# A change to a kernel

A Trainium2 kernel in raw Bass. Each change is traced through the code before it is run; then its result is given, and at the end why.

## The inputs

From the reference program:

~~~python
D_MODEL = 1024
BATCH = 1
SEQ = 256
DEPTH = 2
CHUNK = 64
Q_BLOCK = 128
EPS = 1e-6
NEG = -1e30
T5_BUCKETS = 32
T5_MAX_DIST = 128
MLA_HEADS = 8
MLA_NOPE = 64
MLA_ROPE = 32
MLA_V = 64
MLA_QK = MLA_NOPE + MLA_ROPE
MLA_Q_RANK = 384
MLA_KV_RANK = 256
ROPE_THETA = 10000.0
SWA_HEADS = 8
SWA_KV_HEADS = 2
SWA_GROUP = SWA_HEADS // SWA_KV_HEADS
SWA_HEAD_DIM = 64
SWA_WINDOW = 128
SWA_BAND = SWA_WINDOW // CHUNK
CA_HEADS = 16
CA_HEAD_DIM = 64
CA_LEFT_CHUNKS = 8
CA_REL_PAST = 256
CA_REL_SIZE = CA_REL_PAST + CHUNK
PEER_HEADS = 8
PEER_N_KEYS = 128
PEER_N_EXPERTS = PEER_N_KEYS * PEER_N_KEYS
PEER_HALF = 128
PEER_TOPK = 16
PEER_TOKEN_BLOCK = 128
MLA_IN = MLA_Q_RANK + MLA_KV_RANK + MLA_ROPE
SWA_IN = (SWA_HEADS + 2 * SWA_KV_HEADS) * SWA_HEAD_DIM
EVEN_IN = MLA_IN + SWA_IN
EVEN_MIX = MLA_HEADS * MLA_V + SWA_HEADS * SWA_HEAD_DIM
ODD_IN = 3 * CA_HEADS * CA_HEAD_DIM
ODD_MIX = CA_HEADS * CA_HEAD_DIM
N_EVEN = (DEPTH + 1) // 2
N_ODD = DEPTH // 2
def setup_inputs(seed: int = 0) -> dict:
    key = jax.random.key(seed)
    ks = iter(jax.random.split(key, 32))
    nrm = lambda shape, s: jax.random.normal(next(ks), shape, jnp.float32) * s
    gain = lambda shape: 1.0 + 0.02 * jax.random.normal(next(ks), shape, jnp.float32)
    return {
        "x": nrm((BATCH, SEQ, D_MODEL), 1.0),
        "t5_bias": nrm((T5_BUCKETS, SWA_HEADS), 0.5),
        "norm_mix": gain((DEPTH, D_MODEL)),
        "norm_ffn": gain((DEPTH, D_MODEL)),
        "ev_w_in": nrm((N_EVEN, D_MODEL, EVEN_IN), D_MODEL ** -0.5),
        "ev_w_out": nrm((N_EVEN, EVEN_MIX, D_MODEL), 0.5 * EVEN_MIX ** -0.5),
        "mla_g_cq": gain((N_EVEN, MLA_Q_RANK)),
        "mla_w_uq": nrm((N_EVEN, MLA_Q_RANK, MLA_HEADS, MLA_QK), MLA_Q_RANK ** -0.5),
        "mla_g_ckv": gain((N_EVEN, MLA_KV_RANK)),
        "mla_w_ukv": nrm((N_EVEN, MLA_KV_RANK, MLA_HEADS, MLA_NOPE + MLA_V), MLA_KV_RANK ** -0.5),
        "mla_g_q": gain((N_EVEN, MLA_QK)),
        "mla_g_k": gain((N_EVEN, MLA_QK)),
        "swa_g_q": gain((N_EVEN, SWA_HEAD_DIM)),
        "swa_g_k": gain((N_EVEN, SWA_HEAD_DIM)),
        "swa_sinks": nrm((N_EVEN, SWA_HEADS), 0.5),
        "od_w_in": nrm((N_ODD, D_MODEL, ODD_IN), D_MODEL ** -0.5),
        "od_w_out": nrm((N_ODD, ODD_MIX, D_MODEL), 0.5 * ODD_MIX ** -0.5),
        "ca_g_q": gain((N_ODD, CA_HEAD_DIM)),
        "ca_g_k": gain((N_ODD, CA_HEAD_DIM)),
        "ca_rel_bias": nrm((N_ODD, CA_HEADS, CA_REL_SIZE), 0.5),
        "peer_w_query": nrm((DEPTH, D_MODEL, PEER_HEADS, 2, PEER_HALF), D_MODEL ** -0.5),
        "peer_sub_keys": nrm((DEPTH, PEER_HEADS, 2, PEER_N_KEYS, PEER_HALF), PEER_HALF ** -0.5),
        "peer_u": nrm((DEPTH, PEER_N_EXPERTS, D_MODEL), D_MODEL ** -0.5),
        "peer_v": nrm((DEPTH, PEER_N_EXPERTS, D_MODEL), PEER_HEADS ** -0.5),
    }
def setup_inputs(seed=0):
    import zlib
    import numpy as np
    out = dict(_drawn_inputs(seed))
    spreads = {}
    factors = {'norm_mix': 2.95,
     'mla_g_cq': 4.515,
     'mla_g_ckv': 3.985,
     'mla_g_q': 4.513,
     'mla_g_k': 4.277,
     'swa_g_q': 4.339,
     'swa_g_k': 4.568,
     'swa_sinks': 7.803,
     'ca_g_q': 8.0,
     'ca_g_k': 8.0}
    for name, (base, spread) in spreads.items():
        noise = np.random.default_rng([zlib.crc32(name.encode()), seed]).standard_normal(out[name].shape)
        drawn = base * np.exp(spread * noise) if base else spread * noise
        out[name] = __import__('jax').numpy.asarray(drawn.astype(out[name].dtype))
    for name, factor in factors.items():
        out[name] = (out[name] * factor).astype(out[name].dtype)
    return out
~~~

## The kernel

This version passes the check below. Parts that the changes do not touch are left out, as marked.

~~~python
import concourse.bass as bass
import numpy as np
from concourse import mybir
from concourse.alu_op_type import AluOpType as ALU
from contextlib import ExitStack
F32 = mybir.dt.float32
F32R = mybir.dt.float32r
BF16 = mybir.dt.bfloat16
U32 = mybir.dt.uint32
ACT = mybir.ActivationFunctionType
AX = mybir.AxisListType
P = 128
D = 1024
T = 256
B = T // P
DC = D // P
DEPTH = 2
CHUNK = 64
EPS = 1e-6
BIG_NEG = -1e30
MLA_H, MLA_NOPE, MLA_ROPE, MLA_V = 8, 64, 32, 64
MLA_QK = MLA_NOPE + MLA_ROPE
QR, KVR = 384, 256
LAT = QR + KVR
SWA_H, SWA_KV, HD = 8, 2, 64
# ... lines 26 to 30 left out
REL = 320
# ... lines 32 to 35 left out
R = 4
# ... lines 37 to 39 left out
WIN = {0: 12, 1: 24}
# ... lines 41 to 48 left out
C_COS, C_SIN, C_IOTA, C_IDENT, C_HALF, C_END = 0, 32, 64, 192, 320, 384
G_MIX, G_FFN, G_CQ, G_CKV, G_SQ, G_SK, G_CAQ, G_CAK, G_MQ, G_MK, G_END = 0, 16, 32, 35, 37, 38, 39, 40, 41, 42, 43
# ... lines 51 to 69 left out
def trunk(nc, io, out, t5_scratch):
    ctx = ExitStack()
    with ctx:
        def sb(name, shape, dt=F32):
            return ctx.enter_context(nc.sbuf_tensor(name, shape, dt))
        def sb_shared(name, shape, twin, twin_shape, twin_dt):
            tensor = sb(name, shape, F32 if twin_dt is F32R else F32R)
            place = nc.sbuf_base - 4 * int(np.prod(shape[1:]))
            return tensor, nc.alloc_sbuf_tensor_at(twin, twin_shape, twin_dt, offset=place)
        def sem(name):
            return ctx.enter_context(nc.semaphore(name))
        x = sb("x", [P, B, D])
        big = sb("big", [P, NK * T])
        ring, w_lo = sb_shared("ring", [P, R, 1024], "w_lo", [P, R, 1024], F32R)
        w_hi = sb("w_hi", [P, R, 1024], F32R)
        h_hi, factor_l = sb_shared("h_hi", [P, DC, T], "factor_l", [P, 2, 8, P], F32)
        h_lo, factor_r = sb_shared("h_lo", [P, DC, T], "factor_r", [P, 2, 8, P], F32)
        g_hi = sb("g_hi", [P, 2, T], F32R)
        g_lo = sb("g_lo", [P, 2, T], F32R)
        const = sb("const", [P, C_END])
        gain = sb("gain", [P, G_END])
        grow = sb("grow", [P, 2 * MLA_QK])
        nsink = sb("nsink", [P, SWA_H])
        onehot = sb("onehot", [P, 2, 2, P, 8], BF16)
        iota8 = sb("iota8", [P, P, 8], BF16)
        sel = sb("sel", [P, 3, B, SLOTS])
        gateT = sb("gateT", [P, T])
        indexT = sb("indexT", [P, 2, T], BF16)
# ... lines 98 to 103 stand in the diff
        iota = const[:, C_IOTA:C_IDENT]
        ident = const[:, C_IDENT:C_HALF]
        def view(at, size, parts=P):
            return big[0:parts, at:at + size]
        ring_full = [sem(f"ring_full{i}") for i in range(R)]
        hi_ready = sem("hi_ready")
# ... lines 110 to 116 stand in the diff
        table_in = sem("table_in")
        table_spread = sem("table_spread")
        table_made = sem("table_made")
        table_copied = sem("table_copied")
        table_stored = sem("table_stored")
        out_stored = sem("out_stored")
        S = {(la, n): sem(f"{n}_{la}") for la in range(DEPTH) for n in (
            "squares", "meansq", "invrms", "normed", "transposed", "gained", "split_hi", "split_lo",
            "bias_clear", "bias_in", "bias_neg", "proj_ready", "qk_turned", "qk_ready", "scores",
# ... lines 126 to 128 left out
            "g_used", "gated_hi", "gated_lo", "x_done")}
        S0 = {n: sem(n) for n in ("lat_sq", "lat_ms", "lat_rstd", "lat_normed", "lat_turned",
# ... lines 131 to 135 left out
        head_ms, head_rstd, head_normed = (sem(n) for n in ("head_ms", "head_rstd", "head_normed"))
        counts = {}
        def link(eng, s, ins):
            counts[s.name] = counts.get(s.name, 0) + 1
            ins.then_inc(s, 1)
            eng.wait_ge(s, counts[s.name])
# ... lines 142 to 149 left out
        def load(sp, layer, name, i):
            k = STREAM[layer, name] + i
            w = width(layer, name)
            if k >= R:
                sp.wait_ge(used, k - R + 1)
            sp.dma_start(ring[:, k % R, 0:w], source(layer, name, i)).then_inc(ring_full[k % R], 16)
        def load_loop(sp, layer, name):
            k0 = STREAM[layer, name]
            with sp.Fori(0, NK // R) as g:
                for j in range(R):
                    src = source(layer, name, g * R + j)
                    freed = g * R + (k0 + j - R + 1)
                    lower_first(sp, src.offset * 4, freed)
                    sp.wait_ge(used, freed)
                    sp.dma_start(ring[:, (k0 + j) % R, :], src).then_inc(ring_full[(k0 + j) % R], 16)
        def split_hi(act, k0, i, w=1024):
# ... lines 166 to 168 left out
            nc.scalar.activation(w_hi[:, slot, 0:w], ring[:, slot, 0:w], ACT.Copy).then_inc(hi_ready, 1)
        def split_lo(dve, k0, i, w=1024):
            g, j = i if isinstance(i, tuple) else (i // R, i % R)
            slot = (k0 + j) % R
            dve.wait_ge(hi_ready, g * R + (k0 + j + 1))
            nc.vector.tensor_tensor(w_lo[:, slot, 0:w], ring[:, slot, 0:w],
                                    w_hi[:, slot, 0:w].bitcast(F32), ALU.subtract).then_inc(lo_ready, 1)
# ... lines 176 to 179 left out
        def acts(c, b):
            return h_hi[:, c, b * P:(b + 1) * P], h_lo[:, c, b * P:(b + 1) * P]
        def acts_wide(c):
            return h_hi[:, c, :], h_lo[:, c, :]
        def weights(k, a, n):
            return w_hi[:, k % R, a:a + n], w_lo[:, k % R, a:a + n]
        def acc_bank(b, n):
            return 4 + 2 * b + n
        def norm_base(which):
            return 2 if which else 0
# ... lines 190 to 235 stand in the diff
                    view(4096 + q * 512, 512).rearrange("p (c t) -> p c t", c=4),
# ... lines 237 to 256 stand in the diff
        PROJ = 0
        KV = PROJ + B * EVEN_IN
        QK = KV + B * 1024
        LATN = QK
        SWAN = QK + B * 16 * MLA_QK
        SWAD = SWAN + B * 10 * HD
        QKT = SWAD + B * 4 * HD
# ... lines 264 to 272 left out
        OQK = 0
# ... lines 274 to 276 left out
        OP = OBIAS + 16 * 3 * P
        OSQ = OP
# ... lines 279 to 290 left out
        oqk = view(OQK, B * 2048).rearrange("p (b n) -> p b n", b=B)
# ... lines 292 to 297 left out
        t5_rows = view(T5_AT + SWA_H + REL + SWA_H * CHUNK, SWA_H * REL, CHUNK).rearrange("p (h j) -> p h j", h=SWA_H)
# ... lines 299 to 306 left out
        def bias_tile(la, b, heads=None):
# ... lines 308 to 310 left out
        def bias_dmas(sp, la):
            h = SWA_H if la == 0 else CA_H
            table = t5_scratch if la == 0 else io["rel"]
            for c in range(T // CHUNK):
                first = max(0, c - 2) if la == 0 else 0
                keys = (c + 1 - first) * CHUNK
                q0 = (c % 2) * CHUNK
                src = bass.AP(tensor=table.tensor, offset=REL0 - (c - first) * CHUNK,
                              ap=[[h * REL - 1, CHUNK], [REL, h], [1, keys]])
                sp.dma_start(bias_tile(la, c // 2)[q0:q0 + CHUNK, :, first * CHUNK:(c + 1) * CHUNK],
                             src).then_inc(S[la, "bias_in"], 16)
# ... lines 322 to 360 left out
        def heads_pe(pe, la):
            pe.wait_ge(S[la, "qk_ready"], 8)
# ... lines 363 to 389 left out
        def heads_dve(dve, la):
            dve.wait_ge(S[la, "bias_neg"], 1)
            for i in range(CA_H + 1):
                if i < CA_H:
# ... lines 394 to 398 left out
                    for b in range(B):
                        nc.vector.tensor_tensor_reduce(
                            out=hd.p[b], in0=hd.scores[b], in1=hd.bias[b], scale=1.0,
                            scalar=hd.sink if hd.sink is not None else 3e38, op0=ALU.add, op1=ALU.min,
                            accum_out=hd.nmax[b]).then_inc(S[la, "biased"], 1)
                if i >= 1:
# ... lines 405 to 408 left out
                    for b in range(B):
                        nc.vector.tensor_scalar(hd.p[b], hd.p[b], hd.inv[b], None,
                                                ALU.mult).then_inc(S[la, "p_normed"], 1)
            for q in range(4):
                dve.wait_ge(S[la, "split_hi"], 4 + q + 1)
                at = (slice(None), slice(2 * q, 2 * q + 2))
                nc.vector.tensor_tensor(h_lo[at], ps[:, 4 + q, :].rearrange("p (c t) -> p c t", c=2),
                                        h_hi[at].bitcast(F32), ALU.subtract).then_inc(S[la, "split_lo"], 1)
        def heads_act(act, la):
            for i in range(CA_H + 2):
                if i < CA_H:
                    hd = Head(la, i)
                    for b in range(B):
                        act.wait_ge(S[la, "biased"], 2 * i + b + 1)
                        nc.scalar.activation(hd.p_sink[b], hd.p_sink[b], ACT.Exp, bias=hd.nmax[b], scale=-1.0,
                                             accum_out=hd.sum[b]).then_inc(S[la, "exped"], 1)
                if i >= 2:
# ... lines 426 to 428 left out
                    if j >= 2:
                        act.wait_ge(S[la, "heads_done"], j - 1)
                    nc.scalar.activation(hd.pT, hd.turned, ACT.Copy).then_inc(S[la, "p_ready"], 1)
            for q in range(4):
                act.wait_ge(S[la, "heads_done"], 4 * (q + 1))
# ... lines 434 to 444 stand in the diff
                    pe.wait_ge(S[la, "proj_ready"], 2 * (n - 1))
                for c2 in range(2):
                    for b in range(B):
                        m = product(ps[:, 4 + 2 * (n % 2) + b, 0:w], acts(2 * cc + c2, b),
                                    weights(k0 + i, c2 * w, w), start=cc == 0 and c2 == 0,
                                    stop=cc == per - 1 and c2 == 1)
                m.then_inc(used, 1)
        def wide_pe(pe, la, name, n_chunks, w, acts_at=0, bank0=4):
            k0 = STREAM[la, name]
            for c in range(n_chunks):
                pe.wait_ge(lo_ready, k0 + c + 1)
                for b in range(B):
                    for n in range(2):
                        m = product(ps[:, bank0 + 2 * b + n, 0:w], acts(acts_at + c, b),
                                    weights(k0 + c, n * w, w), start=c == 0, stop=c == n_chunks - 1)
                m.then_inc(used, 1)
        def even_act(act):
            la = 0
# ... lines 463 to 472 stand in the diff
                if i == 5:
                    copy_group(0)
                if i == 9:
                    copy_group(1)
                    nc.scalar.activation(sq_lat, proj[:, :, 0:SWA_COL], ACT.Square).then_inc(S0["lat_sq"], 1)
            split_hi(act, kuq, 0, 768)
            split_hi(act, kuq, 1, 768)
            copy_group(2)
            split_hi(act, kuq, 2, 768)
            for q in range(3):
                act.wait_ge(S0["lat_gained"], q + 1)
                nc.scalar.activation(lat_piece(q, h_hi), lat_piece(q, latg), ACT.Copy).then_inc(S0["lat_hi"], 1)
            nc.scalar.activation(sq_swa, proj[:, :, SWA_COL:SWA_V_COL], ACT.Square).then_inc(S0["swa_sq"], 1)
            split_hi(act, kukv, 0)
            split_hi(act, kukv, 1)
            act.wait_ge(used, kuq + 3)
            for b in range(B):
                for n in range(2):
                    nc.scalar.activation(view(QK + b * 1536 + n * 384, 384), ps[:, 4 + 2 * b + n, 0:384],
                                         ACT.Copy).then_inc(S0["q_out"], 1)
            act.wait_ge(S0["q_out"], 4)
            act.wait_ge(S0["swa_ms"], 1)
            nc.scalar.activation(sq_q, q_heads, ACT.Square).then_inc(S0["q_sq"], 1)
# ... lines 496 to 498 left out
            for b in range(B):
                for n in range(2):
                    nc.scalar.activation(kv[:, b, n * 512:(n + 1) * 512], ps[:, 2 * b + n, :],
                                         ACT.Copy).then_inc(S0["kv_out"], 1)
            act.wait_ge(S0["kv_out"], 4)
            nc.scalar.activation(sq_k, k_nope, ACT.Square).then_inc(S0["k_sq"], 1)
            for q in range(3):
                act.wait_ge(S0["swa_turned"], q + 1)
                dst, g, pairs = ((sqT[:, :, q * P:(q + 1) * P], G_SQ, 4) if q < 2 else (skT, G_SK, 2))
                nc.scalar.activation(dst, ps[:, 4 + q, :].rearrange("p (r t) -> p r t", r=pairs), ACT.Copy,
                                     scale=gain[:, g:g + 1]).then_inc(S0["swa_ready"], 1)
# ... lines 510 to 515 left out
        sq_q = view(ESQ, B * 8 * MLA_QK).rearrange("p (b h d) -> p b h d", b=B, d=MLA_QK)
# ... lines 517 to 524 left out
        TURNS = [(0, 0, 7), (0, 4, 4), (1, 0, 5), (1, 4, 6), (0, 8, 0), (0, 12, 1), (1, 8, 2), (1, 12, 3)]
        def copy_turned(eng, where, g):
            b, r, bank = TURNS[g]
            eng.wait_ge(S[0, "qk_turned"], g + 1)
            dst = qkT[:, r:r + 4, b * P:(b + 1) * P]
            src = ps[0:MLA_QK, bank, :].rearrange("p (r t) -> p r t", r=4)
            c = G_MQ if g < 4 else G_MK
            if where is nc.scalar:
                nc.scalar.activation(dst, src, ACT.Copy, scale=gain[0:MLA_QK, c:c + 1]
                                     ).then_inc(S[0, "qk_ready"], 1)
            else:
# ... lines 536 to 542 stand in the diff
                for n, (part, angle) in enumerate(((0, cos), (1, sin), (0, sin), (1, cos))):
                    nc.gpsimd.tensor_tensor(tables[:, s, n], angle,
                                            g4[:, s, part].unsqueeze(1).to_broadcast([P, B, 16]),
                                            ALU.mult).then_inc(S0["rope_tables"], 1)
        def even_pool(pool):
            pool.wait_ge(S0["rope_tables"], 8)
            pool.wait_ge(S[0, "proj_ready"], 4)
            x1, x2 = proj[:, :, LAT:LAT + 16], proj[:, :, LAT + 16:SWA_COL]
            tmp = [view(KROPE + B * MLA_ROPE + n * 32, 32).rearrange("p (b f) -> p b f", b=B) for n in range(4)]
            for n, v in enumerate((x1, x2, x1, x2)):
                nc.gpsimd.tensor_tensor(tmp[n], v, tables[:, 1, n], ALU.mult).then_inc(S0["k_roped"], 1)
            pool.wait_ge(S0["k_roped"], 4)
            nc.gpsimd.tensor_tensor(krope[:, :, 0:16], tmp[0], tmp[1], ALU.subtract).then_inc(S0["k_roped"], 1)
            nc.gpsimd.tensor_tensor(krope[:, :, 16:], tmp[2], tmp[3], ALU.add).then_inc(S0["k_roped"], 1)
            for name, at, n in (("lat", LAT_MS, 3), ("swa", SWA_MS, 10), ("q", Q_MS, 8), ("k", K_MS, 8)):
                pool.wait_ge(S0[name + "_ms"], 1)
                nc.gpsimd.tensor_tensor(rstd[:, at:at + B * n], stat[:, at:at + B * n],
                                        const[:, C_HALF:C_HALF + B * n], ALU.pow).then_inc(S0[name + "_rstd"], 1)
        def even_dve(dve):
            k0, kuq, kukv, kout = (STREAM[0, n] for n in ("in", "uq", "ukv", "out"))
            for i in range(R, WIN[0]):
# ... lines 564 to 577 left out
            for b in range(B):
                nc.vector.tensor_scalar(latn[:, b, 0:QR], proj[:, b, 0:QR], rs[:, b, 0:1], None, ALU.mult)
                nc.vector.tensor_scalar(latn[:, b, QR:LAT], proj[:, b, QR:LAT], rs[:, b, 1:2], None,
                                        ALU.mult).then_inc(S0["lat_normed"], 1)
            split_lo(dve, kuq, 1, 768)
            for q in range(3):
                dve.wait_ge(S0["lat_turned"], q + 1)
                if q == 2:
                    nc.vector.tensor_scalar(latg[:, 4, :], ps[:, 2, 0:T], gain[:, G_CQ + 4:G_CQ + 5],
                                            None, ALU.mult).then_inc(S0["lat_gained"], 1)
                else:
                    nc.vector.tensor_tensor(
                        lat_piece(q, latg), ps[:, q, :].rearrange("p (c t) -> p c t", c=4),
                        gain[:, G_CQ:G_CQ + 4].unsqueeze(2).to_broadcast([P, 4, P]),
                        ALU.mult).then_inc(S0["lat_gained"], 1)
# ... lines 593 to 602 left out
            nc.vector.tensor_scalar(ms, ms, 1.0 / HD, EPS, ALU.mult, ALU.add).then_inc(S0["swa_ms"], 1)
# ... lines 604 to 615 left out
            half = MLA_ROPE // 2
# ... lines 617 to 630 left out
            nc.vector.tensor_scalar(ms, ms, 1.0 / MLA_QK, EPS, ALU.mult, ALU.add).then_inc(S0["q_ms"], 1)
            split_lo(dve, kout, 0)
            dve.wait_ge(S0["q_rstd"], 1)
            for b in range(B):
                nc.vector.tensor_tensor(
                    q_heads[:, b], q_heads[:, b], ms_view(Q_MS, 8, rstd)[:, b].unsqueeze(2).to_broadcast(
                        [P, MLA_H, MLA_QK]), ALU.mult).then_inc(S0["q_normed"], 1)
            dve.wait_ge(S0["k_sq"], 1)
            ms = ms_view(K_MS, 8)
            link(dve, dve_link, nc.vector.tensor_reduce(ms, sq_k, AX.X, ALU.add))
            link(dve, dve_link, nc.vector.tensor_scalar(ms, ms, 1.0 / MLA_QK, None, ALU.mult))
            nc.vector.tensor_tensor(ms, ms, ms_view(LAT_MS, 3)[:, :, 2:3].to_broadcast([P, B, 8]),
                                    ALU.add).then_inc(S0["k_ms"], 1)
            dve.wait_ge(S0["k_rstd"], 1)
            dve.wait_ge(S0["k_roped"], 6)
            for b in range(B):
                k_rs = ms_view(K_MS, 8, rstd)[:, b].unsqueeze(2)
                nc.vector.tensor_tensor(qk4[:, b, MLA_H:, 0:MLA_NOPE], k_nope[:, b],
                                        k_rs.to_broadcast([P, MLA_H, MLA_NOPE]), ALU.mult)
                nc.vector.tensor_tensor(qk4[:, b, MLA_H:, MLA_NOPE:],
                                        krope[:, b].unsqueeze(1).to_broadcast([P, MLA_H, MLA_ROPE]),
                                        k_rs.to_broadcast([P, MLA_H, MLA_ROPE]),
                                        ALU.mult).then_inc(S0["k_normed"], 1)
            for g in (5, 7):
                copy_turned(dve, nc.vector, g)
# ... lines 656 to 662 stand in the diff
                    m = nc.tensor.transpose(ps[:, b, c * P:(c + 1) * P], latn[:, b, c * P:(c + 1) * P], ident)
                m.then_inc(S0["lat_turned"], 1)
            for b in range(B):
                m = nc.tensor.transpose(ps[:, 2, b * P:(b + 1) * P], latn[:, b, 4 * P:5 * P], ident)
            m.then_inc(S0["lat_turned"], 1)
# ... lines 668 to 673 left out
            for b in range(B):
                for c in range(4):
                    m = nc.tensor.transpose(ps[:, 4 + b, c * P:(c + 1) * P],
                                            swan[:, b, 2 * c:2 * c + 2, :].rearrange("p h d -> p (h d)"), ident)
                m.then_inc(S0["swa_turned"], 1)
            for g in range(2):
                for b in range(B):
                    m = nc.tensor.transpose(ps[:, 6, g * T + b * P:g * T + (b + 1) * P],
                                            swad[:, b, 2 * g:2 * g + 2, :].rearrange("p h d -> p (h d)"), ident)
            m.then_inc(S0["swa_turned"], 1)
            for g, (b, r0, bank) in enumerate(TURNS):
# ... lines 685 to 691 left out
                for r in range(4):
                    m = nc.tensor.transpose(ps[0:MLA_QK, bank, r * P:(r + 1) * P], qk4[:, b, r0 + r, :], ident)
                m.then_inc(S[0, "qk_turned"], 1)
        def odd_act(act):
            k0 = STREAM[1, "in"]
            for i in range(WIN[1] + 2):
                if R <= i < WIN[1]:
                    split_hi(act, k0, i)
# ... lines 700 to 711 stand in the diff
                                    ALU.pow).then_inc(head_rstd, 1)
        def odd_dve(dve):
            k0 = STREAM[1, "in"]
            for i in range(R, WIN[1]):
                split_lo(dve, k0, i)
                if i >= 6 and i % 4 == 2 and i < 22:
                    n = i // 4 - 1
                    for b in range(B):
                        dve.wait_ge(S[1, "proj_ready"], 2 * n + b + 1)
                        m = nc.vector.tensor_reduce(
                            stat[:, b * 32 + n * 8:b * 32 + n * 8 + 8],
                            view(OSQ + (n * B + b) * 512, 512).rearrange("p (h d) -> p h d", d=HD), AX.X, ALU.add)
                    if n == 3:
# ... lines 725 to 760 stand in the diff
        def out_pe(pe, la):
            pe.wait_ge(S[la, "split_lo"], 8)
            wide_pe(pe, la, "out", 8, 512)
        def out_dve(dve, la):
            for c in range(R, 8):
                split_lo(dve, STREAM[la, "out"], c)
            add_acc(dve, la, STREAM[la, "out"] + 8)
        def add_acc(dve, la, done):
            dve.wait_ge(used, done)
            for b in range(B):
# ... lines 771 to 777 stand in the diff
        SC = TAIL
        CAND = SC + B * 2048
        EQ = CAND + 2048
        TV = EQ + 2048
        TI = TV + 256
# ... lines 783 to 791 left out
        def unit_bank(m):
            return ps[:, m % 2, 0:T]
# ... lines 794 to 866 left out
        def peer_act(act, la):
            norm_act(act, la, 1)
            kq, ku = STREAM[la, "wq"], STREAM[la, "u"]
            for i in range(2 * PH + 2):
# ... lines 871 to 874 left out
                if i >= 2:
                    act.wait_ge(used, kq + i - 1)
                    nc.scalar.activation(qTp[:, i - 2, :], unit_bank(i - 2), ACT.Copy).then_inc(S[la, "unit_out"], 1)
# ... lines 878 to 900 left out
            def factors(g, s):
# ... lines 902 to 904 left out
                nc.scalar.activation(factor_r[:, s], onehot[:, s, 1].rearrange("p i t -> p t i"),
                                     ACT.Copy).then_inc(S[la, "r_ready"], 1)
# ... lines 907 to 915 left out
            def v_group(g):
                for j in range(R):
# ... lines 918 to 921 left out
                    nc.scalar.activation(g_hi[:, j % 2, :], big[:, bass.ds((g * R + j) * T, T)],
                                         ACT.Copy).then_inc(S[la, "gated_hi"], 1)
# ... lines 924 to 926 left out
        def top16(dve, values, vals, idx, n, between):
            for r in range(n):
                last = nc.vector.max(vals(r)[:, 0:8], values(r))
                between()
            link(dve, dve_link, last)
            for r in range(n):
                last = nc.vector.max_index(idx(r)[:, 0:8], vals(r)[:, 0:8], values(r))
                between()
            link(dve, dve_link, last)
            for r in range(n):
                last = nc.vector.match_replace(values(r), vals(r)[:, 0:8], values(r), -3.0e38)
                between()
            link(dve, dve_link, last)
            for r in range(n):
                last = nc.vector.max(vals(r)[:, 8:16], values(r))
                between()
            link(dve, dve_link, last)
            for r in range(n):
                last = nc.vector.max_index(idx(r)[:, 8:16], vals(r)[:, 8:16], values(r))
                between()
            link(dve, dve_link, last)
        def peer_dve(dve, la):
# ... lines 949 to 979 left out
            for b in range(B):
# ... lines 981 to 1006 left out
                last = nc.vector.tensor_tensor(
                    sel[:, 2, b, :].rearrange("p (h k) -> p h k", h=PH), gv,
                    gv[:, :, 0:1].to_broadcast([P, PH, TOPK]), ALU.subtract)
                last.then_inc(S[la, "search_done"], 1)
# ... lines 1011 to 1023 left out
            nc.vector.tensor_tensor(
                gates, gates, small[:, 16:32].rearrange("p (b h) -> p b h", b=B).unsqueeze(3)
                .to_broadcast([P, B, PH, TOPK]), ALU.mult).then_inc(S[la, "gates_ready"], 1)
# ... lines 1027 to 1029 left out
            nc.vector.tensor_copy(gateT[:, :], ps[:, 3, 0:T]).then_inc(S[la, "slots_ready"], 1)
# ... lines 1031 to 1043 left out
            def gate(g, s):
                dve.wait_ge(S[la, "g_ready"], 2 * g + s + 1)
                v = acts_big[:, :, bass.ds(g * 16 + 8 * s, 8)]
                nc.vector.tensor_tensor(
                    v, v, ps[:, 2 * s:2 * s + 2, :].rearrange("p b (t i) -> p i (b t)", t=4),
                    ALU.mult).then_inc(S[la, "g_used"], 1)
# ... lines 1050 to 1071 left out
        def keep_scores(dve, la, q):
            dve.wait_ge(S[la, "score_banks"], q + 1)
            for b in range(B):
                nc.vector.tensor_copy(view(SC + b * 2048 + q * 512, 512),
                                      ps[:, score_bank(4 * q, b), :]).then_inc(S[la, "scores_kept"], 1)
        def clear_masked(pool, la):
            for b in range(B):
                t = bias_tile(la, b)
                nc.gpsimd.memset(t[0:CHUNK, :, (2 * b + 1) * CHUNK:], BIG_NEG).then_inc(S[la, "bias_clear"], 1)
                pool.wait_ge(S[la, "bias_clear"], b + 1)
            if la == 0:
                nc.gpsimd.memset(bias_tile(0, 1)[CHUNK:P, :, 0:CHUNK], BIG_NEG).then_inc(S[la, "bias_clear"], 1)
                pool.wait_ge(S[0, "bias_clear"], 3)
        def negate_bias(pool, la):
            pool.wait_ge(S[la, "bias_in"], 16 * (T // CHUNK))
            n = (SWA_H if la == 0 else CA_H) * 3 * P
            at = view(EBIAS if la == 0 else OBIAS, n)
            nc.gpsimd.tensor_scalar(at, at, -1.0, 0.0, ALU.mult, ALU.add).then_inc(S[la, "bias_neg"], 1)
        def factors_pool(pool, la):
            def factors(g, s):
# ... lines 1092 to 1094 left out
                nc.gpsimd.tensor_tensor(
                    factor_l[:, s], onehot[:, s, 0].rearrange("p i t -> p t i"),
                    gateT[:, bass.ds(g * 16 + 8 * s, 8)].unsqueeze(2).to_broadcast([P, 8, P]),
                    ALU.mult).then_inc(S[la, "l_ready"], 1)
            pool.wait_ge(used, STREAM[la, "v"])
            factors(0, 0)
            factors(0, 1)
            with pool.Fori(1, T // 16) as g:
                factors(g, 0)
                factors(g, 1)
# ... lines 1105 to 1127 stand in the diff
                else:
                    for name, n in (("uq", 3), ("ukv", 2)):
                        for i in range(n):
                            load(sp, 0, name, i)
                for i in range(8):
                    load(sp, la, "out", i)
                for i in range(2 * PH):
                    if i == 4:
                        sp.wait_ge(S[la, "heads_done"], CA_H)
                        sp.dma_start(view(KEYS, 16 * P), io[f"keys{la}"]).then_inc(S[la, "keys_in"], 16)
# ... lines 1138 to 1145 stand in the diff
        def _(pool):
            clear_masked(pool, 0)
            nc.gpsimd.memset(view(MASK, T), 0.0).then_inc(pool_link, 1)
            pool.wait_ge(pool_link, 1)
            nc.gpsimd.memset(view(MASK + T - CHUNK, CHUNK, CHUNK), -BIG_NEG).then_inc(pool_link, 1)
# ... lines 1151 to 1157 left out
            norm_pool(pool, 1, 0)
            clear_masked(pool, 1)
            odd_pool(pool)
            negate_bias(pool, 1)
            norm_pool(pool, 1, 1)
# ... lines 1163 to 1169 stand in the diff
                if h >= 4:
# ... lines 1171 to 1176 stand in the diff
            out_pe(pe, 0)
            peer_pe(pe, 0)
            norm_pe(pe, 1, 0)
            odd_pe(pe)
            heads_pe(pe, 1)
# ... lines 1182 to 1184 left out
        def _(act):
            norm_act(act, 0, 0)
            even_act(act)
            heads_act(act, 0)
            out_act(act, 0)
# ... lines 1190 to 1217 stand in the diff
            peer_dve(dve, 0)
            norm_dve(dve, 1, 0)
            odd_dve(dve)
            heads_dve(dve, 1)
            out_dve(dve, 1)
            peer_dve(dve, 1)
def kernel(x, t5_bias, norm_mix, norm_ffn, ev_w_in, ev_w_out, mla_g_cq, mla_w_uq, mla_g_ckv, mla_w_ukv,
# ... lines 1225 to 1260 left out
    for la in range(DEPTH):
# ... lines 1262 to 1269 left out
    io = {n: nc.dram_tensor(f"{n}_dram", a.shape, F32, kind="ExternalInput").ap() for n, a in arrays.items()}
    out = nc.dram_tensor("out", (B, P, D), F32, kind="ExternalOutput").ap()
    t5_scratch = nc.dram_tensor("t5_distances", (CHUNK, SWA_H, REL), F32, kind="Internal").ap()
# ... lines 1273 to 1275 left out
~~~

## The check

Each version is built for the chip and then run in the instruction-level simulator with its race detector on. The run must end, and the outputs must be finite and agree with the reference within bounds. A version can fail by a data race, a semaphore race, a deadlock, NaN or inf, wrong values, a read of memory that it has not written, or a refusal by the build. The simulator fills memory that was never written with NaN and refuses most reads of bytes that still belong to an earlier tile. The race detector takes semaphore waits and drains, with what follows from them, as order. Queue order serves between TensorE's matmuls and transposes, except in the row-tile case below; on another engine it does not order a compute instruction's write after an earlier compute instruction's read, whatever the distance. It also counts as data races, when nothing orders them, two engines on one PSUM bank and 32-partition quadrant, reads included; two matmuls from different row tiles of one tiling mode into one bank and quadrant; and two Pool instructions in which different Q7 cores both read or both write the same 16 partitions, the cores being counted from each operand's start partition. A wait on an engine's compute instruction covers its earlier compute instructions. Most reads of SBUF or PSUM bytes last written under another tensor's name are refused, padding included.

## Change 1, to the kernel above

~~~diff
--- before.py
+++ after.py
@@ -98,6 +98,8 @@
         stat = sb("stat", [P, 64])
         rstd = sb("rstd", [P, 64])
         small = sb("small", [P, 192])
+        x_ms = sb("x_ms", [P, B])
+        x_rstd = sb("x_rstd", [P, B])
         ps = ctx.enter_context(nc.psum_tensor("ps", [P, 8, 512], F32))
         cos = const[:, C_COS:C_SIN].rearrange("p (b f) -> p b f", b=B)
         sin = const[:, C_SIN:C_IOTA].rearrange("p (b f) -> p b f", b=B)
@@ -110,7 +112,8 @@
         lo_ready = sem("lo_ready")
         used = sem("used")
         consts_in = sem("consts_in")
-        consts_neg = sem("consts_neg")
+        const_in = sem("const_in")
+        x_in = [sem(f"x_in{b}") for b in range(B)]
         dve_link = sem("dve_link")
         act_link = sem("act_link")
         pool_link = sem("pool_link")
@@ -190,46 +193,56 @@
         def ahead(la, which):
             name = "wq" if which else "in"
             return [(STREAM[la, name], i, width(la, name)) for i in range(R)]
+        def x_added(eng, la, which, b):
+            if which:
+                eng.wait_ge(S[la, "x_done"], b + 1)
+            elif la:
+                eng.wait_ge(S[0, "x_done"], B + b + 1)
+            else:
+                eng.wait_ge(x_in[b], 16)
         def norm_act(act, la, which):
             n = norm_base(which)
-            if which == 0:
-                if la == 0:
-                    act.wait_ge(consts_in, 16 * 6)
-                else:
-                    act.wait_ge(S[0, "x_done"], 2)
-            else:
-                act.wait_ge(S[la, "x_done"], 1)
-            for b in range(B):
+            for b in range(B):
+                x_added(act, la, which, b)
                 nc.scalar.activation(view(b * D, D), x[:, b, :], ACT.Square,
-                                     accum_out=stat[:, b:b + 1]).then_inc(S[la, "squares"], 1)
+                                     accum_out=x_ms[:, b:b + 1]).then_inc(S[la, "squares"], 1)
+                if which == 0:
+                    for q in range(2 * b, 2 * b + 2):
+                        split_act(act, la, n, q)
             for chunk in ahead(la, which):
                 split_hi(act, *chunk)
-            for q in range(4):
-                act.wait_ge(S[la, "gained"], 2 * n + q + 1)
-                b, half = divmod(q, 2)
-                src = view(4096 + q * 512, 512).rearrange("p (c t) -> p c t", c=4)
-                nc.scalar.activation(h_hi[:, 4 * half:4 * half + 4, b * P:(b + 1) * P], src,
-                                     ACT.Copy).then_inc(S[la, "split_hi"], 1)
+            if which:
+                for q in range(4):
+                    split_act(act, la, n, q)
+        def split_act(act, la, n, q):
+            act.wait_ge(S[la, "gained"], 2 * n + q + 1)
+            b, half = divmod(q, 2)
+            src = view(4096 + q * 512, 512).rearrange("p (c t) -> p c t", c=4)
+            nc.scalar.activation(h_hi[:, 4 * half:4 * half + 4, b * P:(b + 1) * P], src,
+                                 ACT.Copy).then_inc(S[la, "split_hi"], 1)
         def norm_pool(pool, la, which):
             n = norm_base(which)
             pool.wait_ge(S[la, "meansq"], n // 2 + 1)
-            nc.gpsimd.tensor_tensor(rstd[:, 0:B], stat[:, 0:B], const[:, C_HALF:C_HALF + B],
+            nc.gpsimd.tensor_tensor(x_rstd[:, :], x_ms[:, :], const[:, C_HALF:C_HALF + B],
                                     ALU.pow).then_inc(S[la, "invrms"], 1)
         def norm_dve(dve, la, which):
             n = norm_base(which)
-            dve.wait_ge(S[la, "squares"], n + 2)
-            nc.vector.tensor_scalar(stat[:, 0:B], stat[:, 0:B], 1.0 / D, EPS, ALU.mult,
-                                    ALU.add).then_inc(S[la, "meansq"], 1)
-            for chunk in ahead(la, which)[:2]:
-                split_lo(dve, *chunk)
-            dve.wait_ge(S[la, "invrms"], n // 2 + 1)
-            for b in range(B):
-                nc.vector.tensor_scalar(view(2048 + b * D, D), x[:, b, :], rstd[:, b:b + 1], None,
-                                        ALU.mult).then_inc(S[la, "normed"], 1)
-            for chunk in ahead(la, which)[2:]:
-                split_lo(dve, *chunk)
+            def mean():
+                dve.wait_ge(S[la, "squares"], n + 2)
+                nc.vector.tensor_scalar(x_ms[:, :], x_ms[:, :], 1.0 / D, EPS, ALU.mult,
+                                        ALU.add).then_inc(S[la, "meansq"], 1)
+            if which:
+                mean()
+                for chunk in ahead(la, which)[:2]:
+                    split_lo(dve, *chunk)
+                dve.wait_ge(S[la, "invrms"], n // 2 + 1)
+                for b in range(B):
+                    nc.vector.tensor_scalar(view(2048 + b * D, D), x[:, b, :], x_rstd[:, b:b + 1], None,
+                                            ALU.mult).then_inc(S[la, "normed"], 1)
+                for chunk in ahead(la, which)[2:]:
+                    split_lo(dve, *chunk)
             g0 = (G_FFN if which else G_MIX) + DC * la
-            for q in range(4):
+            def gained(q):
                 half = q % 2
                 dve.wait_ge(S[la, "transposed"], 2 * n + q + 1)
                 nc.vector.tensor_tensor(
@@ -237,20 +250,31 @@
                     ps[:, q, :].rearrange("p (c t) -> p c t", c=4),
                     gain[:, g0 + 4 * half:g0 + 4 * half + 4].unsqueeze(2).to_broadcast([P, 4, P]),
                     ALU.mult).then_inc(S[la, "gained"], 1)
-            for q in range(4):
+            def lo(q):
                 b, half = divmod(q, 2)
                 dve.wait_ge(S[la, "split_hi"], 4 * n + q + 1)
                 src = view(4096 + q * 512, 512).rearrange("p (c t) -> p c t", c=4)
                 at = (slice(None), slice(4 * half, 4 * half + 4), slice(b * P, (b + 1) * P))
                 nc.vector.tensor_tensor(h_lo[at], src, h_hi[at].bitcast(F32),
                                         ALU.subtract).then_inc(S[la, "split_lo"], 1)
+            for q in range(4):
+                gained(q)
+            for q in range(4):
+                lo(q)
+            if which == 0:
+                for chunk in ahead(la, which):
+                    split_lo(dve, *chunk)
+                mean()
         def norm_pe(pe, la, which):
             n = norm_base(which)
             for b in range(B):
-                pe.wait_ge(S[la, "normed"], n + b + 1)
+                if which:
+                    pe.wait_ge(S[la, "normed"], b + 1)
+                else:
+                    x_added(pe, la, which, b)
                 for c in range(DC):
-                    m = nc.tensor.transpose(ps[:, 2 * b + c // 4, (c % 4) * P:(c % 4 + 1) * P],
-                                            view(2048 + b * D + c * P, P), ident)
+                    src = view(2048 + b * D + c * P, P) if which else x[:, b, c * P:(c + 1) * P]
+                    m = nc.tensor.transpose(ps[:, 2 * b + c // 4, (c % 4) * P:(c % 4 + 1) * P], src, ident)
                     if c % 4 == 3:
                         m.then_inc(S[la, "transposed"], 1)
             pe.wait_ge(S[la, "split_lo"], 4 * n + 4)
@@ -434,11 +458,11 @@
                 nc.scalar.activation(h_hi[:, 2 * q:2 * q + 2, :],
                                      ps[:, 4 + q, :].rearrange("p (c t) -> p c t", c=2),
                                      ACT.Copy).then_inc(S[la, "split_hi"], 1)
-        def in_pe(pe, la):
+        def in_pe(pe, la, first, last):
             k0 = STREAM[la, "in"]
             w = 480 if la == 0 else 512
             per = 4
-            for i in range(WIN[la]):
+            for i in range(first, last):
                 n, cc = divmod(i, per)
                 pe.wait_ge(lo_ready, k0 + i + 1)
                 if cc == 0 and n >= 2:
@@ -463,10 +487,11 @@
             k0, kuq, kukv, kout = (STREAM[0, n] for n in ("in", "uq", "ukv", "out"))
             def copy_group(n):
                 act.wait_ge(used, k0 + 4 * (n + 1))
+                act.wait_ge(S[0, "invrms"], 1)
                 for b in range(B):
                     nc.scalar.activation(proj[:, b, n * 480:(n + 1) * 480],
-                                         ps[:, 4 + 2 * (n % 2) + b, 0:480],
-                                         ACT.Copy).then_inc(S[la, "proj_ready"], 1)
+                                         ps[:, 4 + 2 * (n % 2) + b, 0:480], ACT.Copy,
+                                         scale=x_rstd[:, b:b + 1]).then_inc(S[la, "proj_ready"], 1)
                 act.wait_ge(S[la, "proj_ready"], 2 * (n + 1))
             for i in range(R, WIN[0]):
                 split_hi(act, k0, i, 960)
@@ -536,7 +561,8 @@
                 nc.vector.tensor_scalar(dst, src, gain[0:MLA_QK, c:c + 1], None,
                                         ALU.mult).then_inc(S[0, "qk_ready"], 1)
         def rope_tables_pool(pool):
-            pool.wait_ge(consts_in, 16 * 6)
+            pool.wait_ge(const_in, 16)
+            pool.wait_ge(consts_in, 16 * 3)
             g4 = grow[:, :].rearrange("p (s d) -> p s d", s=2)[:, :, MLA_NOPE:].rearrange(
                 "p s (n f) -> p s n f", n=2)
             for s in range(2):
@@ -656,7 +682,7 @@
             for c in range(1, R):
                 split_lo(dve, kout, c)
         def even_pe(pe):
-            in_pe(pe, 0)
+            in_pe(pe, 0, 0, WIN[0])
             for b in range(B):
                 pe.wait_ge(S0["lat_normed"], b + 1)
                 for c in range(4):
@@ -700,12 +726,18 @@
                 if i >= 5 and i % 4 == 1:
                     n = i // 4 - 1
                     act.wait_ge(used, k0 + i - 1)
+                    act.wait_ge(S[1, "invrms"], 1)
                     for b in range(B):
                         bank = ps[:, 4 + 2 * (n % 2) + b, :]
                         if n < 4:
-                            nc.scalar.activation(view(OSQ + (n * B + b) * 512, 512), bank, ACT.Square)
+                            nc.scalar.activation(view(OSQ + (n * B + b) * 512, 512), bank, ACT.Square,
+                                                 scale=x_rstd[:, b:b + 1])
                         dst = oqk[:, b, n * 512:(n + 1) * 512] if n < 4 else ov[:, b, (n - 4) * 512:(n - 3) * 512]
-                        nc.scalar.activation(dst, bank, ACT.Copy).then_inc(S[1, "proj_ready"], 1)
+                        nc.scalar.activation(dst, bank, ACT.Copy,
+                                             scale=x_rstd[:, b:b + 1]).then_inc(S[1, "proj_ready"], 1)
+                if i == 23:
+                    for g in range(0, 4, 2):
+                        copy_odd(act, nc.scalar, g)
         def odd_pool(pool):
             pool.wait_ge(head_ms, 1)
             nc.gpsimd.tensor_tensor(rstd[:, 0:64], stat[:, 0:64], const[:, C_HALF:C_HALF + 64],
@@ -725,36 +757,43 @@
                         link(dve, dve_link, m)
                         nc.vector.tensor_scalar(stat[:, 0:64], stat[:, 0:64], 1.0 / HD, EPS, ALU.mult,
                                                 ALU.add).then_inc(head_ms, 1)
+                if i in (19, 20):
+                    dve.wait_ge(head_rstd, 1)
+                    b = i - 19
+                    v = oqk[:, b, :].rearrange("p (h d) -> p h d", d=HD)
+                    nc.vector.tensor_tensor(
+                        v, v, rstd[:, b * 32:(b + 1) * 32].unsqueeze(2).to_broadcast([P, 32, HD]),
+                        ALU.mult).then_inc(head_normed, 1)
+                if i == 23:
+                    for g in range(1, 4, 2):
+                        copy_odd(dve, nc.vector, g)
+            for g in range(5, 8, 2):
+                copy_odd(dve, nc.vector, g)
             for c in range(R):
                 split_lo(dve, STREAM[1, "out"], c)
-            dve.wait_ge(head_rstd, 1)
-            for b in range(B):
-                v = oqk[:, b, :].rearrange("p (h d) -> p h d", d=HD)
-                nc.vector.tensor_tensor(v, v, rstd[:, b * 32:(b + 1) * 32].unsqueeze(2).to_broadcast([P, 32, HD]),
-                                        ALU.mult).then_inc(head_normed, 1)
-            for g in range(1, 8, 2):
-                copy_odd(dve, nc.vector, g)
         def copy_odd(eng, where, g):
             b, quad = divmod(g, 4)
             eng.wait_ge(S[1, "qk_turned"], g + 1)
             dst = oqkT[:, 4 * quad:4 * quad + 4, b * P:(b + 1) * P]
-            src = ps[:, g, :].rearrange("p (r t) -> p r t", r=4)
+            src = ps[:, quad, :].rearrange("p (r t) -> p r t", r=4)
             gcol = gain[:, G_CAQ + quad // 2:G_CAQ + quad // 2 + 1]
             if where is nc.scalar:
                 nc.scalar.activation(dst, src, ACT.Copy, scale=gcol).then_inc(S[1, "qk_ready"], 1)
             else:
                 nc.vector.tensor_scalar(dst, src, gcol, None, ALU.mult).then_inc(S[1, "qk_ready"], 1)
         def odd_pe(pe):
-            in_pe(pe, 1)
-            for g in range(8):
-                b, quad = divmod(g, 4)
+            in_pe(pe, 1, 0, WIN[1] - 4)
+            for b in range(B):
                 pe.wait_ge(head_normed, b + 1)
-                if g == 4:
-                    pe.wait_ge(S[1, "proj_ready"], 12)
-                for r in range(4):
-                    c = 4 * quad + r
-                    m = nc.tensor.transpose(ps[:, g, r * P:(r + 1) * P], oqk[:, b, c * P:(c + 1) * P], ident)
-                m.then_inc(S[1, "qk_turned"], 1)
+                for quad in range(4):
+                    if b:
+                        pe.wait_ge(S[1, "qk_ready"], 4)
+                    for r in range(4):
+                        c = 4 * quad + r
+                        m = nc.tensor.transpose(ps[:, quad, r * P:(r + 1) * P], oqk[:, b, c * P:(c + 1) * P], ident)
+                    m.then_inc(S[1, "qk_turned"], 1)
+                if b == 0:
+                    in_pe(pe, 1, WIN[1] - 4, WIN[1])
         def out_act(act, la):
             for c in range(R, 8):
                 split_hi(act, STREAM[la, "out"], c)
@@ -771,7 +810,7 @@
                 for n in range(2):
                     v = x[:, b, n * 512:(n + 1) * 512]
                     m = nc.vector.tensor_tensor(v, v, ps[:, acc_bank(b, n), :], ALU.add)
-            m.then_inc(S[la, "x_done"], 1)
+                m.then_inc(S[la, "x_done"], 1)
         QTP = 8192
         KEYS = QTP + 16 * T
         TAIL = SCRATCH_I2 * T
@@ -1105,23 +1144,26 @@
         block = ctx.enter_context(nc.Block())
         @block.sync
         def _(sp):
-            for c, (dst, src) in enumerate(((const, io["const"]), (gain, io["gain"]), (grow, io["grow"]),
-                                            (nsink, io["sink"]))):
-                sp.dma_start(dst[:, :], src).then_inc(consts_in, 16)
-            for b in range(B):
-                sp.dma_start(x[:, b, :], io["x"][b]).then_inc(consts_in, 16)
-            for i in range(R):
-                load(sp, 0, "in", i)
             sp.dma_start(t5, io["t5"]).then_inc(table_in, 16)
             sp.dma_start(t5_hot, io["t5_onehot"]).then_inc(table_in, 16)
-            sp.wait_ge(table_copied, SWA_H)
-            sp.dma_start(t5_scratch, t5_rows).then_inc(table_stored, 16)
-            sp.wait_ge(table_stored, 16)
-            sp.wait_ge(S[0, "bias_clear"], 3)
-            bias_dmas(sp, 0)
+            sp.dma_start(const[:, :], io["const"]).then_inc(const_in, 16)
+            sp.dma_start(x[:, 0, :], io["x"][0]).then_inc(x_in[0], 16)
+            for dst, src in ((gain, io["gain"]), (grow, io["grow"]), (nsink, io["sink"])):
+                sp.dma_start(dst[:, :], src).then_inc(consts_in, 16)
+            load(sp, 0, "in", 0)
+            sp.dma_start(x[:, 1, :], io["x"][1]).then_inc(x_in[1], 16)
+            for i in range(1, R):
+                load(sp, 0, "in", i)
             for la in range(DEPTH):
                 for i in range(R if la == 0 else 0, WIN[la]):
+                    if la == 0 and i == R + 1:
+                        sp.wait_ge(table_copied, SWA_H)
+                        sp.dma_start(t5_scratch, t5_rows).then_inc(table_stored, 16)
                     load(sp, la, "in", i)
+                if la == 0:
+                    sp.wait_ge(table_stored, 16)
+                    sp.wait_ge(S[0, "bias_clear"], 3)
+                    bias_dmas(sp, 0)
                 if la == 1:
                     sp.wait_ge(S[1, "bias_clear"], 2)
                     bias_dmas(sp, 1)
@@ -1138,8 +1180,8 @@
                     load(sp, la, "wq", i)
                 load_loop(sp, la, "u")
                 load_loop(sp, la, "v")
-            sp.wait_ge(S[1, "x_done"], 2)
-            for b in range(B):
+            for b in range(B):
+                sp.wait_ge(S[1, "x_done"], B + b + 1)
                 sp.dma_start(out[b], x[:, b, :]).then_inc(out_stored, 16)
             sp.wait_ge(out_stored, 16 * B)
         @block.gpsimd
@@ -1163,7 +1205,6 @@
             factors_pool(pool, 1)
         @block.tensor
         def _(pe):
-            norm_pe(pe, 0, 0)
             pe.wait_ge(table_in, 32)
             pe.wait_ge(table_spread, 1)
             for h in range(SWA_H):
@@ -1171,6 +1212,8 @@
                     pe.wait_ge(table_copied, h - 3)
                 nc.tensor.matmul(ps[0:CHUNK, 4 + h % 4, 0:REL], t5_spread[:, h, :], t5_hot,
                                  start=True, stop=True).then_inc(table_made, 1)
+            pe.wait_ge(const_in, 16)
+            norm_pe(pe, 0, 0)
             pe.wait_ge(table_copied, SWA_H)
             even_pe(pe)
             heads_pe(pe, 0)
@@ -1190,28 +1233,29 @@
             peer_act(act, 0)
             norm_act(act, 1, 0)
             odd_act(act)
+            for g in range(4, 8, 2):
+                copy_odd(act, nc.scalar, g)
             for c in range(R):
                 split_hi(act, STREAM[1, "out"], c)
-            for g in range(0, 8, 2):
-                copy_odd(act, nc.scalar, g)
             heads_act(act, 1)
             out_act(act, 1)
             peer_act(act, 1)
         @block.vector
         def _(dve):
-            dve.wait_ge(consts_in, 16 * 6)
-            nc.vector.tensor_scalar(gain[:, G_MQ:G_MQ + 1], gain[:, G_MQ:G_MQ + 1], -MLA_QK ** -0.5, None, ALU.mult)
-            for c in (G_SQ, G_CAQ):
-                nc.vector.tensor_scalar(gain[:, c:c + 1], gain[:, c:c + 1], -HD ** -0.5, None, ALU.mult)
-            link(dve, dve_link, nc.vector.tensor_scalar(nsink[:, :], nsink[:, :], -1.0, None, ALU.mult))
-            nc.vector.tensor_copy(iota8[:, :, :], iota.unsqueeze(2).to_broadcast([P, P, 8]))
-            norm_dve(dve, 0, 0)
             dve.wait_ge(table_in, 32)
             nc.vector.tensor_copy(t5_spread, t5.unsqueeze(2).to_broadcast([T5_BUCKETS, SWA_H, CHUNK])
                                   ).then_inc(table_spread, 1)
             for h in range(SWA_H):
                 dve.wait_ge(table_made, h + 1)
                 nc.vector.tensor_copy(t5_rows[:, h, :], ps[0:CHUNK, 4 + h % 4, 0:REL]).then_inc(table_copied, 1)
+            dve.wait_ge(consts_in, 16 * 3)
+            norm_dve(dve, 0, 0)
+            nc.vector.tensor_scalar(gain[:, G_MQ:G_MQ + 1], gain[:, G_MQ:G_MQ + 1], -MLA_QK ** -0.5, None, ALU.mult)
+            for c in (G_SQ, G_CAQ):
+                nc.vector.tensor_scalar(gain[:, c:c + 1], gain[:, c:c + 1], -HD ** -0.5, None, ALU.mult)
+            link(dve, dve_link, nc.vector.tensor_scalar(nsink[:, :], nsink[:, :], -1.0, None, ALU.mult))
+            dve.wait_ge(const_in, 16)
+            nc.vector.tensor_copy(iota8[:, :, :], iota.unsqueeze(2).to_broadcast([P, P, 8]))
             even_dve(dve)
             heads_dve(dve, 0)
             out_dve(dve, 0)
~~~

### Trace

1. The diff in order.
 - New `x_ms`, `x_rstd` `[P, B]`. `consts_neg` is replaced by `const_in` and `x_in[b]`.
 - `x_added` picks the wait on x per block. `norm_act`, `norm_dve`, `norm_pe` and `norm_pool` change: with `which == 0` the raw x is transposed into banks 0-3, and the rms factor moves past the projection.
 - `in_pe` takes a range. `copy_group` and `odd_act` scale by `x_rstd`. `rope_tables_pool` has new waits.
 - Layer 1: head normalization and, for b = 0, the turns and `copy_odd` move into the projection; the turns now use banks 0-3 twice.
 - `add_acc` increments `x_done` per block.
 - The sync queue is reordered, with the table store inside the "in" loads. PE and DVE do the table first, and the DVE constant scaling comes after the norm.

2. Is the deferred scale the same mathematics? `(x * gain) @ W * rstd` equals the old product, since rstd is one value per token and the token is the output partition. `copy_group` covers all three groups, and `odd_act` covers n = 0..5. The Square has `scale=x_rstd[:, b:b + 1]` before squaring, so OSQ holds the squares of the scaled values. A `[P, 1]` scale is legal, since the Trainium skill's ScalarE page gives ACTIVATE as `func(scale * in + bias)` with pointer operands. Equal.

3. Who writes `x_ms` and `x_rstd` before the first read? ACT writes both `x_ms` columns (squares 1, 2), DVE waits `squares >= n + 2` and writes, and Pool waits `meansq >= n // 2 + 1` and writes `x_rstd`. ACT waits `invrms >= 1`, as does DVE (n // 2 + 1 = 2) for `which == 1`. The next squares rewrite `x_ms` only after `x_done`, which lies behind the projection and those `invrms` waits. Closed for both layers.

4. Can the `which == 0` norm lock up? ACT: square b0, then splits q0 and q1 wait gained 1 and 2, then square b1, splits q2 and q3, then the `split_hi` chunks. DVE: gained 0..3 wait transposed 1..4, lo 0..3 wait split_hi 1..4, four `split_lo`, then `mean` waits squares 2. PE's transposes wait only on x. DVE never waits for ACT's second square before gained(3), so no circle forms.

5. Could ACT's wait on `invrms` close a larger circle? PE at i = 8 of layer 0 waits `proj_ready` 2, hence Pool's `norm_pool`, which waits on `meansq`. That needs only the norm and four chunks already loaded. Bias DMAs now follow load 11, which waits `used >= 8`, reachable after `copy_group(0)`. A Pool stream that waited on `bias_in` before its first `norm_pool` would hang. Its middle lines, 1151-1157, are left out, and the printed layer 1 order puts `norm_pool` first.

6. The start-up waits. PE waits `const_in` 16 before using ident, and x[b] has its own semaphore per DMA. DVE waits `consts_in` 48, all three DMAs, before reading gain. Pool reads `C_HALF` after `meansq`, which follows PE's wait on `const_in`. `iota8` waits `const_in`. The scaling of `G_MQ`, `G_SQ` and `G_CAQ` touches columns outside G_MIX, and their ACT readers wait on turned data made after DVE's later work; the `link` wait covers the earlier ones. No reader precedes its writer.

7. Table first: is `big` safe? In the old code the `t5` and `t5_hot` loads had no order against the norm's views over 0..6144, so they lie outside them. `t5_rows` begins 840 elements above `T5_AT`, hence above 6144 too. Banks 4-7 hold the table, 0-3 the norm, and `even_pe` still waits `table_copied` 8.

8. The store's completion is now awaited only after load 11. Can something overwrite `t5_rows` during the DMA? `proj` spans 0..2880, which is disjoint. `sq_lat` and the latent statistics can run after group 1, before any uq chunk proves `table_stored`. `T5_AT`, `ESQ` and `KROPE` have their defining lines left out, so no overlap can be shown. DRAM reads of `t5_scratch` follow `table_stored` 16.

9. `x_done`: each `add_acc` adds 2, `m.then_inc` now sitting inside the b loop. After out: 1, 2; after peer: 3, 4. The waits are `b + 1` for ffn, `B + b + 1` for layer 1 and for the stores. On x_done 3 PE writes banks 0, 1 while DVE reads banks 6, 7 for b = 1. DVE's reads of banks 0-3 are earlier in its order than that increment. ACT reads only block 0 of x. Matches.

10. Layer 1 counts. DVE at i = 18 waits `proj_ready` 8, met by ACT at i = 17 on used k0 + 16. Pool makes `head_rstd`; DVE at i = 19, 20 raises `head_normed` 1, 2. PE finishes chunks 0..19, waits 1, and turns quads 0..3 into banks 0-3 (`qk_turned` 1..4). Load 23 needs used k0 + 20, which is reached before the turns. ACT and DVE at i = 23 split chunk 23 first, then copy g = 0, 2 and g = 1, 3. PE runs chunks 20..23; chunk 20 waits `proj_ready` 8, so banks 6, 7 are free. No circle.

11. Are banks 0-3 reused safely for b = 1? PE waits `qk_ready` 4. Increments 5 and above need `qk_turned` 5, which comes after that wait, so 4 can only mean g = 0..3. Both readers are done. The semaphore is not ambiguous.

12. The removed `proj_ready` 12 wait guarded banks 4-7 and `ov`. `heads_pe` waits `qk_ready` 8, and ACT's g = 4, 6 copies come after its i = 25 group copies. A wait on the later ACT instruction covers them. `oqkT` is written after the OSQ reads, since those precede `head_ms`.

13. Space grows by two tiny tensors, so no sum is needed. The new operands are SBUF for Pool, and PSUM is touched only by PE, ACT and DVE.

14. Weighing: no printed line gives a failure. The riskiest new access is the second turn into banks 0-3, closed by `pe.wait_ge(S[1, "qk_ready"], 4)`. The remaining doubt is the late `table_stored` wait against regions with unprinted offsets. The forecast is a pass.

Verdict before the run: it passes the check (chance of passing: 77 in 100).

### Result

The version passed the check.

## Why change 1 passed

A near version failed with a data race:

~~~text
RaceCondition: Single-core race (core 0)
WRITE(big) without proper synchronization with prior op WRITE(big) which is Activation instruction #1, but this WRITE is only synchronized with Activation instructions through #0.
Prior Instruction I-3911 : ACT Activation wait:S[x_in0]>=16 out=[dt.float32@big_set+28672:[[32768, 128], [1, 1024]], dt.float32@x_ms_set:[[2, 128], [1, 1]]] in=[dt.float32@x_set:[[2048, 128], [1, 1024]], 0, 1, 0] func=ActivationFunctionType.Square  update:S[squares_0]++1
[cut]
~~~

From that version to this one:

~~~diff
--- before.py
+++ after.py
@@ -115,5 +115,4 @@
         const_in = sem("const_in")
         x_in = [sem(f"x_in{b}") for b in range(B)]
-        consts_neg = sem("consts_neg")
         dve_link = sem("dve_link")
         act_link = sem("act_link")
@@ -192,5 +191,4 @@
         def norm_base(which):
             return 2 if which else 0
-        SQUARES = 28672
         def ahead(la, which):
             name = "wq" if which else "in"
@@ -207,5 +205,5 @@
             for b in range(B):
                 x_added(act, la, which, b)
-                nc.scalar.activation(view(SQUARES + b * D, D), x[:, b, :], ACT.Square,
+                nc.scalar.activation(view(b * D, D), x[:, b, :], ACT.Square,
                                      accum_out=x_ms[:, b:b + 1]).then_inc(S[la, "squares"], 1)
                 if which == 0:
~~~

It holds because the sum-of-squares scratch stays where later writers are ordered behind it. In `norm_act` the destination is `view(b * D, D)`, elements 0 to 2047 of `big`, which the passing kernel also used. In the new flow no normalized x is written for `which == 0`. The table and mask work that starts early has no wait on ACT's squares. Elements 0 to 2047 are next covered by `proj` (`PROJ = 0`) in layer 0 and by `oqk` (`OQK = 0`) in layer 1. Both are written only after `act.wait_ge(S[0, "invrms"], 1)` or its layer 1 twin. That wait implies `meansq`, which implies `squares` 2.

The near version differs in `SQUARES = 28672` and `view(SQUARES + b * D, D)`. Its message names the first Square (wait on `x_in0`, output at `big_set+28672`, 1024 elements) as the prior write. A later write to `big` is ordered only through Activation #0. The message cuts off that second writer. It is likely one of the start-up writers to the upper part of `big`, which do not wait on `squares`. The rule comes from the message and the check: two writes to the same bytes need a semaphore wait or a drain, or what follows from them, between them, except where TensorE's queue order serves. Removing `consts_neg` changes nothing there.

On a chip. No chip run of this version is shown, and a pass in the simulator leaves that open.

The trace in hindsight. The forecast was right. Steps 3 and 7 come closest to the deciding place: step 3 gives the chain `squares`, `meansq`, `invrms`, and step 7 argues that the table loads lie outside elements 0 to 6144. Neither says who next overwrites the Square output at 0 to 2047, so the risk that the near version shows is closed only by implication. Step 14 ranks the second turn into banks 0-3 as the riskiest access; its `qk_ready` 4 argument stands. Steps 5 and 8 rested on left-out lines (Pool's start order, `T5_AT`, `ESQ`, `KROPE`); the pass settles both doubts for the simulator.

To carry over. When a norm is reordered so that table or mask work starts earlier, check the throwaway output of each Square too: find the next writer of those bytes on any engine and the wait that puts it after the Square.
